# A change to a kernel

A Trainium2 kernel in raw Bass. Each change is traced through the code before it is run; then its result is given, and at the end why.

## The inputs

From the reference program:

~~~python
D_MODEL = 1024
BATCH = 1
SEQ = 512
DEPTH = 1
GRID_W = 64
MIX_WIDTH = D_MODEL
NA_HEADS = 8
NA_WIDTH = MIX_WIDTH // 2
NA_HEAD_DIM = NA_WIDTH // NA_HEADS
NA_WIN_ROWS = 8
NA_WIN_COLS = 16
HG_HEADS = 4
HG_WIDTH = MIX_WIDTH // 4
HG_VAL_DIM = HG_WIDTH // HG_HEADS
HG_KEY_DIM = 64
HG_KWIDTH = HG_HEADS * HG_KEY_DIM
HG_CHUNK = 64
MEM_TOKENS = 256
MEM_HEADS = 4
MEM_WIDTH = MIX_WIDTH // 4
MEM_HEAD_DIM = MEM_WIDTH // MEM_HEADS
IN_SPLITS = (NA_WIDTH, NA_WIDTH, NA_WIDTH,
             HG_KWIDTH, HG_KWIDTH, HG_KWIDTH,
             HG_WIDTH, HG_WIDTH,
             MEM_WIDTH)
IN_WIDTH = sum(IN_SPLITS)
PEER_HEADS = 8
PEER_NKEYS = 128
PEER_TOPK = 16
PEER_QDIM = 256
N_EXPERTS = PEER_NKEYS * PEER_NKEYS
PEER_BLOCK = 128
RMS_EPS = 1e-6
kernel_name = 'hybrid_natten_hgrn2_memxattn_peer_encoder'
_drawn_inputs = setup_inputs
def setup_inputs(seed: int = 0) -> dict:
    key = jax.random.key(seed)
    ks = jax.random.split(key, 16)
    nrm = lambda k, shape, scale: jax.random.normal(k, shape, jnp.float32) * scale
    return {
        'x': nrm(ks[0], (BATCH, SEQ, D_MODEL), 1.0),
        'mem': nrm(ks[1], (BATCH, MEM_TOKENS, D_MODEL), 1.0),
        'attn_norm_g': 1.0 + nrm(ks[2], (DEPTH, D_MODEL), 0.02),
        'w_in': nrm(ks[3], (DEPTH, D_MODEL, IN_WIDTH), D_MODEL ** -0.5),
        'na_rpb': nrm(ks[4], (DEPTH, NA_HEADS, 2 * NA_WIN_ROWS - 1, 2 * NA_WIN_COLS - 1), 0.1),
        'hg_lower_bound': nrm(ks[5], (2, DEPTH + 1, HG_KWIDTH), 0.1),
        'hg_out_norm_g': 1.0 + nrm(ks[6], (DEPTH, HG_WIDTH), 0.02),
        'mem_norm_g': 1.0 + nrm(ks[7], (DEPTH, D_MODEL), 0.02),
        'w_mem_kv': nrm(ks[8], (DEPTH, D_MODEL, 2 * MEM_WIDTH), D_MODEL ** -0.5),
        'w_out': nrm(ks[9], (DEPTH, MIX_WIDTH, D_MODEL), MIX_WIDTH ** -0.5),
        'ffn_norm_g': 1.0 + nrm(ks[10], (DEPTH, D_MODEL), 0.02),
        'peer_w_query': nrm(ks[11], (DEPTH, D_MODEL, PEER_HEADS * PEER_QDIM), D_MODEL ** -0.5),
        'peer_sub_keys': nrm(ks[12], (DEPTH, PEER_HEADS, 2, PEER_NKEYS, PEER_QDIM // 2), (PEER_QDIM // 2) ** -0.5),
        'peer_u': nrm(ks[13], (DEPTH, N_EXPERTS, D_MODEL), D_MODEL ** -0.5),
        'peer_v': nrm(ks[14], (DEPTH, N_EXPERTS, D_MODEL), 0.5),
        'final_norm_g': 1.0 + nrm(ks[15], (D_MODEL,), 0.02),
    }
def setup_inputs(seed=0):
    import zlib
    import numpy as np
    out = dict(_drawn_inputs(seed))
    spreads = {}
    factors = {'hg_out_norm_g': 13.135,
     'mem_norm_g': 5.814,
     'final_norm_g': 8.187,
     'na_rpb': 6.743,
     'ffn_norm_g': 3.519}
    for name, (base, spread) in spreads.items():
        noise = np.random.default_rng([zlib.crc32(name.encode()), seed]).standard_normal(out[name].shape)
        drawn = base * np.exp(spread * noise) if base else spread * noise
        out[name] = __import__('jax').numpy.asarray(drawn.astype(out[name].dtype))
    for name, factor in factors.items():
        out[name] = (out[name] * factor).astype(out[name].dtype)
    return out
~~~

## The kernel

This version passes the check below. Parts that the changes do not touch are left out, as marked.

~~~python
from contextlib import ExitStack
import numpy as np
import concourse.bass as bass
from concourse import mybir
F32 = mybir.dt.float32
F32R = mybir.dt.float32r
U32 = mybir.dt.uint32
ALU = mybir.AluOpType
ACT = mybir.ActivationFunctionType
AX = mybir.AxisListType
P = 128
T, D, MEM = 512, 1024, 256
NT, KD, MT = T // P, D // P, MEM // P
EPS = 1e-6
GRID_W = 64
ROWS = T // GRID_W
NA_HEADS, MEM_HEADS, HG_HEADS, HD = 8, 4, 4, 64
WIN = 16
MAXK = 3 * P
RING_SLOTS = 4
FILL_FIRST = 3
SCALE = float(HD) ** -0.5
# ... lines 23 to 26 left out
HPS = 2
PH, NKEYS, TOPK = 8, 128, 16
NEG = -3.0e38
MASKED = -1.0e30
BANKS = 8
BANK = 512
# ... lines 33 to 35 left out
QEVERY = 3
# ... lines 37 to 41 left out
PICK_LAG = 4
GATES_AT = EARLY_ROUTING - 4
class Tally:
    def __init__(self, sem):
        self.sem, self.n = sem, 0
    def inc(self, ins):
        ins.then_inc(self.sem, 1)
        self.n += 1
        return self.n
# ... lines 51 to 62 left out
    for hp in range(HPS):
# ... lines 64 to 89 left out
def weight_order():
    order = []
    for job in mix_jobs():
        kind, a, b, _ = job
# ... lines 94 to 103 left out
        elif kind == "mq":
            order.append(("z", CT_MQ + a))
        elif kind == "naq":
            order.append(("z", CT_NAQ + a))
        elif kind == "nak":
            order.append(("z", CT_NAK + a))
        elif kind == "nav":
            order.append(("z", CT_NAV + a))
# ... lines 112 to 117 stand in the diff
def mask_parts():
    return [(1, slice(0, MAXK), 0), (0, slice(P, MAXK), MAXK), (NT - 1, slice(0, 2 * P), MAXK + 2 * P)]
def build_mix(nc, dram, keep, psum):
    jobs = mix_jobs()
    at = {job[:3]: n for n, job in enumerate(jobs)}
# ... lines 123 to 131 left out
    keep["spare"] = keep["joint"].enter_context(nc.sbuf_tensor("spare", [P, D], F32))
    with ExitStack() as ctx:
        def sb(name, shape, dt=F32):
            return ctx.enter_context(nc.sbuf_tensor(name, shape, dt))
        def sem(name):
            return ctx.enter_context(nc.semaphore(name))
        ident, hg_out = keep["ident"], keep["hg_out"]
        naq, nak, nav = keep["naq"], keep["nak"], keep["nav"]
        mq, mk, mv = keep["mq"], keep["mk"], keep["mv"]
        xn = sb("xn", [P, NT - 1, D])
# ... lines 142 to 150 left out
        gain_o = sb("gain_o", [P, HPS])
# ... lines 152 to 155 left out
        nvT = sb("nvT", [P, T])
        masks = sb("masks", [P, LEVELS + 1, P])
        halves = sb("halves", [P, P])
        ss = sb("ss", [P, NT + MT])
        std = sb("std", [P, NT + MT])
        rstd = sb("rstd", [P, NT + MT])
        eps = sb("eps", [P, 1])
# ... lines 163 to 176 left out
        oT = mem_sb[:, 0, :].rearrange("p (h t) -> p h t", h=HPS)
# ... lines 178 to 181 left out
        sil = inter[:, 0, 0:2, :]
        QF, KF, QB, KB = range(4)
        s_const, s_mem, s_bias, s_mask = sem("const_in"), sem("mem_in"), sem("bias_in"), sem("mask_in")
        s_x = [sem(f"x_in{i}") for i in range(NT)]
        s_late = sem("late_const_in")
        s_w = [sem(f"w_in{i}") for i in range(WSLOTS)]
        s_sq, s_std, s_rstd, s_xn = sem("sumsq"), sem("std"), sem("rstd"), sem("xn_ready")
# ... lines 189 to 191 left out
        s_dec, s_exp, s_qk = sem("decay_in"), sem("decay_exp"), sem("qk_ready")
# ... lines 193 to 246 left out
        def _(sp):
# ... lines 248 to 251 left out
            for n, (kind, ct) in enumerate(weights):
# ... lines 253 to 257 left out
                src = dram["w_in"][ct] if kind == "z" else dram["w_kv"][ct]
# ... lines 259 to 264 left out
            bias = bias_table(keep)
            done = 0
            for slot in range(WSLOTS - 1):
                heads = slice(done, min(NA_HEADS, (slot + 1) * KD * P // MAXK))
                done = heads.stop
# ... lines 270 to 280 left out
        def _(act):
            for dst, name in consts:
                act.dma_start(dst, dram[name]).then_inc(s_const, 16)
            act.wait_ge(s_rstd, 1)
            act.activation(std[:, 0:1], eps[:, 0:1], ACT.Sqrt).then_inc(s_sq, 1)
            for i in range(NT):
                act.wait_ge(s_x[i], 16)
                act.activation(squares[:, i, :], xn_of(i), ACT.Square, accum_out=ss[:, i:i + 1]).then_inc(s_sq, 1)
            act.wait_ge(s_sq, NT + 1)
            act.activation(std[:, 0:NT], ss[:, 0:NT], ACT.Sqrt, bias=eps[:, 0:1], scale=1.0 / D).then_inc(s_std, 1)
            act.wait_ge(s_mem, 16 * MT)
            for i in range(MT):
                act.activation(dec[:, i, :, :].rearrange("p a t -> p (a t)"), mem_sb[:, i, :], ACT.Square,
                               accum_out=ss[:, NT + i:NT + i + 1]).then_inc(s_sq, 1)
            act.wait_ge(s_sq, NT + MT + 1)
            act.activation(std[:, NT:], ss[:, NT:], ACT.Sqrt, bias=eps[:, 0:1], scale=1.0 / D).then_inc(s_std, 1)
            for dst, name in late_consts:
                act.dma_start(dst, dram[name]).then_inc(s_late, 16)
            act.wait_ge(s_const, 16 * len(consts))
            def empty(key):
                n = at[key]
                act.wait_ge(pe_done, n + 1)
                src = bank(n)
                kind, a, b = key
                if kind == "mT":
                    return act.activation(mT[:, a, :], src[:, 0:MEM], ACT.Identity, scale=gain_m[:, a:a + 1])
                if kind == "e":
                    return act.activation(kk[:, a, b, :], src, ACT.Exp, scale=-1.0)
                if kind == "q":
                    return act.copy(q[:, a, :], src)
                if kind == "iz":
                    if a:
                        act.wait_ge(pe_done, at[("iT", 0, 0)] + 1)
                    return act.copy(nvT[:], src)
                if kind == "iT":
                    return act.copy(v[:, :, a * P:(a + 1) * P], src.rearrange("p (n c) -> p n c", n=NT))
                if kind == "mk":
# ... lines 318 to 331 stand in the diff
                    return act.copy(nav[:, :, a * P:(a + 1) * P], src.rearrange("p (n c) -> p n c", n=NT))
                if kind == "g":
                    return act.copy(gz[:, a, :], src)
                if kind == "x":
                    m = b
# ... lines 337 to 339 left out
                    if 0 < m < NT - 1:
                        act.copy(row[:, 0:m * P], src[:, 0:m * P])
                    if m < NT - 1:
                        return act.copy(row[:, (m + 1) * P:], src[:, (m + 1) * P:])
                    return act.copy(row[:, 0:m * P], src[:, 0:m * P])
                if kind == "ms":
                    return act.activation(orst[:, a, :], src, ACT.Sqrt, bias=eps[:, 0:1])
# ... lines 347 to 349 left out
            def level_exps(hp, lv):
                s = level_step(hp, lv)
                act.wait_ge(s_dec, 4 * (s + 1))
                act.activation(dec[:, s % 2, :, :], dec[:, s % 2, :, :], ACT.Exp).then_inc(s_exp, 1)
            def inter_exps(hp):
                act.wait_ge(s_idec, 2 * (hp + 1))
                if hp == 0:
                    act.activation(ebt[:], arr[:, :, :, :, P], ACT.Exp).then_inc(s_ebt, 1)
                act.activation(inter[:, hp, 1:3, :], inter[:, hp, 1:3, :], ACT.Exp).then_inc(s_iexp, 1)
                act.activation(inter[:, hp, QF, :].rearrange("p (n t) -> p n t", n=NT),
                               arr[:, 0, hp, :, 1:P + 1], ACT.Exp).then_inc(s_iexp, 1)
                act.activation(inter[:, hp, KB, :].rearrange("p (n t) -> p n t", n=NT),
                               arr[:, 1, hp, :, 0:P], ACT.Exp).then_inc(s_iexp, 1)
            def split_w(h):
# ... lines 364 to 366 left out
                act.copy(w_hi[:, h % HALVES, :, :], half_raw(h)).then_inc(s_whi, 1)
# ... lines 368 to 404 left out
        def _(pool):
# ... lines 406 to 458 left out
        def _(dve):
# ... lines 460 to 474 left out
            def empty(key):
                n = at[key]
                dve.wait_ge(pe_done, n + 1)
                src = bank(n)
                kind, a, b = key
                if kind == "hT":
                    dve.wait_ge(s_hhi, a + 1)
                    dve.scalar_tensor_tensor(h_lo[:, a, :], src, gain_a[:, a:a + 1], h_hi[:, a, :].bitcast(F32),
                                             ALU.mult, ALU.subtract).then_inc(dve_ev, 1)
                if kind == "mT":
                    dve.tensor_scalar(mT[:, a, :], src[:, 0:MEM], gain_m[:, a:a + 1], None, ALU.mult).then_inc(dve_ev, 1)
                if kind == "lev":
# ... lines 487 to 490 left out
                    s4 = src.rearrange("p (n t) -> p n t", n=NT)
                    if lv == 0:
                        if h >= 2:
                            dve.wait_ge(pe_done, at[("o", 0, 0)] + 1)
                        dve.tensor_tensor(diag(h), s4, mask, ALU.mult).then_inc(dve_ev, 1)
# ... lines 496 to 498 left out
                if kind == "o":
                    dve.tensor_copy(oT[:, a, :], src).then_inc(dve_ev, 1)
                    dve.wait_ge(dve_ev, emptied[n][1])
                    dve.tensor_tensor(osq[:, a, :], oT[:, a, :], oT[:, a, :], ALU.mult).then_inc(s_osq, 1)
            fin = Tally(s_fin)
            def silu_gate(hp):
                dve.wait_ge(s_sil, 1)
                fin.inc(dve.tensor_scalar(sil[:, hp, :], sil[:, hp, :], 1.0, None, ALU.add))
                dve.wait_ge(s_fin, fin.n)
                fin.inc(dve.reciprocal(sil[:, hp, :], sil[:, hp, :]))
                dve.wait_ge(s_fin, fin.n)
                fin.inc(dve.tensor_tensor(sil[:, hp, :], sil[:, hp, :], gz[:, hp, :], ALU.mult))
            def head_norm(hp):
                await_emptied(dve, ("ms", hp, 0))
                dve.wait_ge(s_late, 16 * len(late_consts))
                fin.inc(dve.reciprocal(orst[:, hp, :], orst[:, hp, :]))
# ... lines 515 to 522 stand in the diff
                    dve.wait_ge(s_qk, 3 * (s - 1))
                X = [arr[:, d, hp, :, 1 - d:P + 1 - d] for d in range(2)]
                dq = halves_of(dec[:, s % 2, 0, :].rearrange("p (n t) -> p n t", n=NT), lv)
                dk = halves_of(dec[:, s % 2, 1, :].rearrange("p (n t) -> p n t", n=NT), lv)
                xf, xb = halves_of(X[0], lv), halves_of(X[1], lv)
                mf, mb = mid_of(0, hp, lv), mid_of(1, hp, lv)
                for dst, a, b in ((dq[:, :, :, 1, :], xf[:, :, :, 1, :], mf), (dq[:, :, :, 0, :], mb, xb[:, :, :, 0, :]),
                                  (dk[:, :, :, 0, :], mf, xf[:, :, :, 0, :]), (dk[:, :, :, 1, :], xb[:, :, :, 1, :], mb)):
                    dve.tensor_tensor(dst, a, b, ALU.subtract).then_inc(s_dec, 1)
# ... lines 532 to 542 left out
            for job in jobs:
                split_next(rest_w, job)
                if job == next(j for j in jobs if j[0] == "e"):
                    dve.wait_ge(s_std, 3)
                    dve.tensor_scalar(lb1[:], lbt[:], 1.0, None, ALU.add).then_inc(s_lb, 1)
                    dve.wait_ge(s_lb, 2)
                    dve.reciprocal(lb[:], lb1[:]).then_inc(s_lb, 1)
                    dve.wait_ge(s_lb, 3)
                    dve.tensor_scalar(lb1[:], lb[:], -1.0, 1.0, ALU.mult, ALU.add).then_inc(s_lb, 1)
# ... lines 552 to 560 left out
                if job[:3] == ("iT", 1, 0):
                    await_emptied(dve, ("e", 1, 1))
                    dve.tensor_scalar(kk[:], kk[:], 1.0, None, ALU.add).then_inc(s_gate, 1)
# ... lines 564 to 592 left out
        def _(pe):
# ... lines 594 to 602 left out
            def project(out, p):
                for second in range(2):
                    h = 2 * p + second
                    await_rest(pe, h)
                    for j in range(KD // 2):
                        k = second * (KD // 2) + j
                        for a, b in ((w_hi, h_hi), (w_hi, h_lo), (w_lo, h_hi)):
                            last = pe.matmul(out, a[:, h % HALVES, j, :], b[:, k, :],
                                             start=(k == 0 and a is w_hi and b is h_hi), stop=(k == KD - 1 and a is w_lo))
                    if not second:
                        last.then_inc(s_half, 1)
                return last
# ... lines 615 to 673 left out
            def cross_pair(n, hp, m):
# ... lines 675 to 677 left out
                for t in others:
                    far = abs(t - m)
                    for side in range(2):
# ... lines 681 to 688 left out
                        last = pe.matmul(bank(n + side)[:, t * P:(t + 1) * P], kt, qt, start=True, stop=True)
# ... lines 690 to 694 left out
            for n, job in enumerate(jobs):
# ... lines 696 to 707 left out
                if n == first_z:
                    await_emptied(pe, ("hT", KD - 1, 0))
                if job[:3] == ("mk", 0, 0):
                    await_emptied(pe, ("mT", KD - 1, 0))
                    await_emptied(pe, ("mT", KD - 2, 0))
# ... lines 713 to 723 stand in the diff
        def sem(name):
            return ctx.enter_context(nc.semaphore(name))
        ident, x_sb, hg_out = keep["ident"], keep["x"], keep["hg_out"]
        h2hi, h2lo = keep["h2hi"], keep["h2lo"]
        naq, nak, nav = keep["naq"], keep["nak"], keep["nav"]
# ... lines 729 to 742 stand in the diff
        eps = sb("eps2", [P, 1])
        gain = sb("gain_f", [P, KD])
        s_x = sem("x_again")
        s_in, s_wo, s_u0 = sem("gain_in"), sem("wout_in"), sem("u_first_in")
        s_score, s_max, s_exp, s_inv, s_prob = (sem("score"), sem("nmax_ready"),
                                                          sem("exp_done"), sem("inv_ready"), sem("prob_ready"))
        s_turned, s_probT, s_pv, s_out, s_bm = (sem("turned"), sem("probT_ready"), sem("pv"), sem("mix_ready"),
                                                sem("bm_ready"))
        s_proj, s_x2, s_sq, s_std, s_rstd, s_h2 = (sem("proj"), sem("x2"), sem("sumsq2"), sem("std2_r"),
                                                   sem("rstd2_r"), sem("h2_ready"))
# ... lines 753 to 845 stand in the diff
                dve.wait_ge(s_score, u + 1)
                if pair < PAIRS_NA:
# ... lines 848 to 859 stand in the diff
            def normalise(u):
                w = width(u)
# ... lines 862 to 922 stand in the diff
                            h = 2 * pair + side
                            v = nav[:, kt, h * HD:(h + 1) * HD]
# ... lines 925 to 966 stand in the diff
    WSLOTS, SSLOTS = 3, 4
    keep["carry"] = ExitStack()
    keep["acts"] = nc.dram_tensor("acts_first", [NKEYS, NKEYS, GATHERED], F32).ap()
    keep["u_hi2"] = keep["carry"].enter_context(nc.sbuf_tensor("u_hi2", [P, 2, KD, P], F32R))
    keep["u_lo2"] = keep["carry"].enter_context(nc.sbuf_tensor("u_lo2", [P, 2, KD, P], F32R))
    with ExitStack() as ctx:
        def sb(name, shape, dt=F32):
            return ctx.enter_context(nc.sbuf_tensor(name, shape, dt))
        def sem(name):
            return ctx.enter_context(nc.semaphore(name))
        ident, chosen, acts = keep["ident"], keep["chosen"], keep["acts"]
# ... lines 978 to 1000 left out
        s_in = sem("keys_in")
# ... lines 1002 to 1009 left out
        s_gin, s_gexp, s_g, s_turn, s_out = (sem("gate_in"), sem("gate_exp"), sem("gate_steps"), sem("chosen_pe"),
# ... lines 1011 to 1021 left out
        def _(sp):
# ... lines 1023 to 1043 left out
        def _(act):
# ... lines 1045 to 1092 left out
        def key_numbers(eng, h):
            for c in range(2):
                dst = pick[:, h % 2, c, :, :].rearrange("p n (s a) -> p n s a", a=TOPK)
# ... lines 1096 to 1108 left out
        def _(pool):
# ... lines 1110 to 1235 left out
def build_gates(nc, dram, keep, psum):
# ... lines 1237 to 1242 left out
    PIECES = 8
# ... lines 1244 to 1246 left out
    with ExitStack() as ctx:
        def sb(name, shape, dt=F32):
            return ctx.enter_context(nc.sbuf_tensor(name, shape, dt))
        def sem(name):
            return ctx.enter_context(nc.semaphore(name))
# ... lines 1252 to 1372 left out
        def _(act):
# ... lines 1374 to 1390 left out
            def store(c, piece):
# ... lines 1392 to 1394 left out
                rows = slice(piece * w, (piece + 1) * w)
# ... lines 1396 to 1412 left out
def build_experts(nc, dram, keep, psum):
# ... lines 1414 to 1418 left out
    VG = 4 * PER
# ... lines 1420 to 1425 left out
    with ExitStack() as ctx:
        def sb(name, shape, dt=F32):
            return ctx.enter_context(nc.sbuf_tensor(name, shape, dt))
        def sem(name):
            return ctx.enter_context(nc.semaphore(name))
        x_sb, gates, acts, iota = keep["x"], keep["gates"], keep["acts"], keep["iota"]
# ... lines 1432 to 1435 left out
        eps = sb("eps4", [P, 1])
# ... lines 1437 to 1447 left out
        rows = sb("rows", [P, VG, D])
        fgain = sb("fgain", [P, D])
        junk = sb("junk", [P, D])
        ss = sb("ss4", [P, NT])
        std = sb("std4", [P, NT])
        rstd = sb("rstd4", [P, NT])
# ... lines 1454 to 1460 left out
        s_out, s_quad = sem("out_pe"), sem("quad_pe")
        s_picked, s_flat, s_index, s_spot, s_coef, s_window = (sem("picked_in"), sem("flat_r"), sem("index_r"),
                                                               sem("spot_in"), sem("coef_r"), sem("window_r"))
        s_acc, s_fg, s_sq, s_std, s_rstd, s_fin, s_store = (sem("acc_r"), sem("fgain_in"), sem("sumsq4"), sem("std4_r"),
# ... lines 1465 to 1488 left out
        def _(sp):
            def load_v(n, s):
                wait(sp, s_vlo, n - E + 1)
                sp.dma_start(v_raw[:, s, :], dram["peer_v"][bass.ds(n, 1), :, :].rearrange("a j d -> j (a d)")).then_inc(s_v[s], 16)
# ... lines 1493 to 1495 left out
            def loads(it, kind):
                for e in range(E):
                    if inside(kind, e, 4):
                        n, s, _ = tile_of(it, e, 4)
                        wait(sp, s_ulo, it * E + e - 1)
                        sp.dma_start(u_raw[:, s, :, :], dram["peer_u"][bass.ds(n, 1), :, :, :]
                                     .rearrange("a p k j -> p (a k) j")).then_inc(s_u[s], 16)
                    if inside(kind, e, 3):
                        n, s, _ = tile_of(it, e, 3)
                        load_v(n, s)
                    if e % 2 == 0 and inside(kind, e, 2):
                        n, s, _ = tile_of(it, e, 2)
                        load_g(n, s // 2)
            sp.dma_start(picked[:], keep["picked"]).then_inc(s_picked, 16)
            load_v(0, 0)
            load_g(0, 0)
            load_v(1, 1)
            load_v(2, 2)
            over_rounds(sp, loads)
# ... lines 1515 to 1521 stand in the diff
        @block.gpsimd
        def _(pool):
            pool.memset(coef[:], 0.0).then_inc(s_coef, 1)
            values = dram["peer_v"].rearrange("i j d -> (i j) d")
            spots = acts.rearrange("i j (t a) -> (i j t) a", a=1)
# ... lines 1527 to 1534 left out
            def gather_rows(r):
                if r == ROUNDS - 1:
                    pool.wait_ge(s_ulo, NKEYS - 2)
                    for j in range(4):
                        t = token(QUADS - 1, j)
                        pool.indirect_dma_start(last_rows[:, j, :], None, values,
# ... lines 1541 to 1555 left out
        def _(act):
            def split_u(n, s, turn):
# ... lines 1558 to 1562 left out
                act.copy(u_hi[:, s % 2, :, :], u_raw[:, s, :, :]).then_inc(s_uhi, 1)
# ... lines 1564 to 1596 left out
        def _(dve):
# ... lines 1598 to 1615 left out
            def accumulate(i, half, bank):
                dst = x_sb[:, i, half * BANK:(half + 1) * BANK]
# ... lines 1618 to 1631 left out
            def body(it, kind):
                for e in range(E):
                    if inside(kind, e, 2):
                        n, s, _ = tile_of(it, e, 2)
                        rest_u(n, s)
                    if kind != "first":
                        half = half_of(it, kind)
# ... lines 1639 to 1656 left out
            for c in range(2):
                half = slice(c * P, (c + 1) * P)
# ... lines 1659 to 1758 left out
def build(nc, dram):
    gates = nc.dram_tensor("gates", [T // CHUNK, NKEYS, NKEYS, CHUNK], F32).ap()
    acts = nc.dram_tensor("acts", [EARLY, NKEYS, T], F32).ap()
    with ExitStack() as ctx:
        def sb(where, name, shape, dt=F32, side=None):
            return where.enter_context(nc.sbuf_tensor(name, shape, dt, side=side))
        psum = ctx.enter_context(nc.psum_tensor("psum", [P, BANKS, BANK], F32))
        keep = {"gates": gates, "acts": acts, "ident": sb(ctx, "ident", [P, P])}
        keep["gates_out"] = [ctx.enter_context(nc.semaphore(f"gates_out{i}")) for i in range(2)]
        with ExitStack() as mixing:
            keep["ring"] = sb(mixing, "wring", [P, RING_SLOTS * KD * P])
            keep["hg_out"] = sb(mixing, "hg_out", [P, HPS, T])
            keep["naq"] = sb(mixing, "naq", [P, 4, T])
            keep["nak"] = sb(mixing, "nak", [P, 4, T])
            keep["nav"] = sb(mixing, "nav", [P, NT, NA_HEADS * HD])
            keep["mq"] = sb(mixing, "mq", [P, 2, T])
# ... lines 1775 to 1815 left out
    dram = {k[3:]: nc.dram_tensor(k, v.shape, F32, kind="ExternalInput").ap() for k, v in arrays.items()}
# ... lines 1817 to 1820 left out
~~~

## The check

Each version is built for the chip and then run in the instruction-level simulator with its race detector on. The run must end, and the outputs must be finite and agree with the reference within bounds. A version can fail by a data race, a semaphore race, a deadlock, NaN or inf, wrong values, a read of memory that it has not written, or a refusal by the build. The simulator fills memory that was never written with NaN and refuses most reads of bytes that still belong to an earlier tile. The race detector takes semaphore waits and drains, with what follows from them, as order. Queue order serves between TensorE's matmuls and transposes, except in the row-tile case below; on another engine it does not order a compute instruction's write after an earlier compute instruction's read, whatever the distance. It also counts as data races, when nothing orders them, two engines on one PSUM bank and 32-partition quadrant, reads included; two matmuls from different row tiles of one tiling mode into one bank and quadrant; and two Pool instructions in which different Q7 cores both read or both write the same 16 partitions, the cores being counted from each operand's start partition. A wait on an engine's compute instruction covers its earlier compute instructions. Most reads of SBUF or PSUM bytes last written under another tensor's name are refused, padding included.

## Change 1, to the kernel above

~~~diff
--- before.py
+++ after.py
@@ -112,6 +112,8 @@
         elif kind == "g":
             order.append(("z", CT_G + a))
     return order
+def columns_of(rows, t):
+    return rows.rearrange("(r c) d -> c r d", c=GRID_W)[t * WIN:(t + 1) * WIN]
 def bias_table(keep):
     return keep["ring"][:, 0:NA_HEADS * MAXK].rearrange("p (h k) -> p h k", h=NA_HEADS)
 NT_MASKS = 3
@@ -318,14 +320,12 @@
                     return act.copy(mk[:], src.rearrange("p (n c) -> p n c", n=2))
                 if kind == "mv":
                     return act.copy(mv[:], src.rearrange("p (n c) -> p n c", n=2))
-                if kind == "mq":
-                    return act.activation(mq[:, a, :], src, ACT.Identity, scale=SCALE)
-                if kind in ("naq", "nak", "nav"):
+                if kind in ("mq", "naq", "nak", "nav"):
                     if kind == "nav":
                         act.wait_ge(pe_done, at[("navT", a - 1, 0) if a else ("iT", 1, 0)] + 1)
-                    dst = {"naq": naq[:, a, :], "nak": nak[:, a, :], "nav": nvT[:]}[kind]
+                    dst = {"mq": mq[:, min(a, 1), :], "naq": naq[:, a, :], "nak": nak[:, a, :], "nav": nvT[:]}[kind]
                     dst, src = dst.rearrange("p (c r) -> p r c", r=ROWS), src.rearrange("p (r c) -> p r c", r=ROWS)
-                    if kind == "naq":
+                    if kind in ("mq", "naq"):
                         return act.activation(dst, src, ACT.Identity, scale=SCALE)
                     return act.copy(dst, src)
                 if kind == "navT":
@@ -515,8 +515,9 @@
                 dve.wait_ge(s_fin, fin.n)
                 fin.inc(dve.tensor_tensor(oT[:, hp, :], oT[:, hp, :], orst[:, hp, :], ALU.mult))
                 dve.wait_ge(s_fin, fin.n)
-                fin.inc(dve.scalar_tensor_tensor(hg_out[:, hp, :], oT[:, hp, :], gain_o[:, hp:hp + 1], sil[:, hp, :],
-                                                 ALU.mult, ALU.mult))
+                by_row = lambda ap: ap.rearrange("p (r c) -> p r c", r=ROWS)
+                fin.inc(dve.scalar_tensor_tensor(hg_out[:, hp, :].rearrange("p (c r) -> p r c", r=ROWS), by_row(oT[:, hp, :]),
+                                                 gain_o[:, hp:hp + 1], by_row(sil[:, hp, :]), ALU.mult, ALU.mult))
             def decays(hp, lv):
                 s = level_step(hp, lv)
                 if s >= 2:
@@ -713,11 +714,13 @@
                 run(n, job[:3]).then_inc(pe_done, 1)
 def build_attention(nc, dram, keep, psum):
     PAIRS_NA, PAIRS = NA_HEADS // 2, (NA_HEADS + MEM_HEADS) // 2
-    UNITS = PAIRS * 2 * NT
-    NA_UNITS = PAIRS_NA * 2 * NT
-    S_SLOTS, T_SLOTS, T_LAG, V_LAG = 6, 4, 4, 6
-    B_SLOTS = 4
+    STEPS = PAIRS * NT
+    UNITS = 2 * STEPS
+    S_SLOTS, T_SLOTS, T_LAG, V_LAG = 6, 4, 4, 3
     MID, EDGE = MAXK, 2 * P
+    TURN_BANK, VALUE_BANK, H2_BANK, PROJ_BANK = 2, 4, 5, 6
+    PIECES = ((4, 5), (0, 1), (2, 3), (6, 7))
+    ADD_AT, SCALE_AT, TURN_AT = 4, 5, 5
     with ExitStack() as ctx:
         def sb(name, shape, dt=F32):
             return ctx.enter_context(nc.sbuf_tensor(name, shape, dt))
@@ -729,14 +732,15 @@
         mq, mk, mv = keep["mq"], keep["mk"], keep["mv"]
         mixT = sb("mixT", [P, PAIRS, T])
         bias = bias_table(keep)
-        bm = sb("bias_masked", [P, B_SLOTS, MID + 2 * EDGE])
+        bm = sb("bias_masked", [P, NA_HEADS, MID + 2 * EDGE])
         prob = sb("prob", [P, S_SLOTS, MAXK])
         probT = sb("probT", [P, T_SLOTS, MAXK])
-        nmax = sb("nmax", [P, UNITS])
-        total = sb("total", [P, UNITS])
-        inv = sb("inv", [P, UNITS])
+        small = keep["ring"][:, NA_HEADS * MAXK:NA_HEADS * MAXK + 3 * UNITS].rearrange("p (n u) -> p n u", n=3)
+        nmax = small[:, 0, :]
+        total = small[:, 1, :]
+        inv = small[:, 2, :]
         w_out = sb("w_out", [P, KD, D])
-        h2 = keep["ring"][:, 0:NT * D].rearrange("p (n d) -> p n d", n=NT)
+        h2 = keep["ring"][:, 0:2 * D].rearrange("p (n d) -> p n d", n=2)
         ss = sb("ss2", [P, NT])
         std = sb("std2", [P, NT])
         rstd = sb("rstd2", [P, NT])
@@ -753,93 +757,107 @@
         s_hT, s_hi, s_lo = sem("h2T_pe"), sem("h2hi_r"), sem("h2lo_r")
         block = ctx.enter_context(nc.Block())
         def unit(u):
-            pair, g, side = u // (2 * NT), (u // 2) % NT, u % 2
+            g, pair, side = u // (2 * PAIRS), (u // 2) % PAIRS, u % 2
             return pair, side, g, (key_tiles(g) if pair < PAIRS_NA else [0, 1])
+        def is_na(u):
+            return unit(u)[0] < PAIRS_NA
         def width(u):
             return P * len(unit(u)[3])
         def rows(side):
             return slice(side * HD, side * HD + HD)
+        def score_bank(u):
+            return (0, 1, PROJ_BANK, PROJ_BANK + 1)[u % 4] if u < 2 * PAIRS else u % 2
+        def score_user(u):
+            return max((v for v in range(u) if score_bank(v) == score_bank(u)), default=None)
+        def tile_at(c, after):
+            t, off = divmod(c - after, PAIRS)
+            return t - 1 if off == 0 and 1 <= t <= NT else None
         @block.sync
         def _(sp):
-            sp.dma_start(x_sb[:], dram["x"].rearrange("(n p) d -> p n d", p=P)).then_inc(s_x, 16)
-            sp.dma_start(gain[:], dram["ffn_norm_g"]).then_inc(s_in, 16)
-            sp.dma_start(w_out[:], dram["w_out"].rearrange("(k p) n -> p k n", p=P)).then_inc(s_wo, 16)
+            for n in range(NT):
+                sp.dma_start(x_sb[:, n, :], columns_of(dram["x"], n)).then_inc(s_x, 16)
+                if n == 0:
+                    sp.dma_start(gain[:], dram["ffn_norm_g"]).then_inc(s_in, 16)
+                    sp.dma_start(w_out[:], dram["w_out"].rearrange("(k p) n -> p k n", p=P)).then_inc(s_wo, 16)
             for n in range(USLOTS):
                 sp.dma_start(keep["u_raw"][:, n, :, :], dram["peer_u"][n]).then_inc(s_u0, 16)
             sp.wait_ge(s_u0, 16 * USLOTS)
+        PARTS = sorted(mask_parts(), key=lambda part: part[0])
         def masked_of(h, g):
-            _, of, start = next(part for part in mask_parts() if part[0] == (g if g in (0, NT - 1) else 1))
-            return bm[:, h % B_SLOTS, start:start + of.stop - of.start], of
-        def masked_bias(eng, h):
-            for g, of, start in mask_parts():
-                wide = slice(start, start + of.stop - of.start)
-                last = eng.tensor_tensor(bm[:, h % B_SLOTS, wide], keep["spare"][:, wide], bias[:, h, of], ALU.add)
-            last.then_inc(s_bm, 1)
+            _, of, start = next(part for part in PARTS if part[0] == (g if g in (0, NT - 1) else 1))
+            return bm[:, h, start:start + of.stop - of.start], of
+        def masked_count(h, g):
+            return (0, 1, 1, 2)[g] * NA_HEADS + h + 1
+        def masked_bias(eng, kind, h):
+            _, of, start = PARTS[kind]
+            wide = slice(start, start + of.stop - of.start)
+            eng.tensor_tensor(bm[:, h, wide], keep["spare"][:, wide], bias[:, h, of], ALU.add).then_inc(s_bm, 1)
         @block.gpsimd
         def _(pool):
-            pool.wait_ge(s_bm, 1)
-            masked_bias(pool, 1)
-            for h in range(2, NA_HEADS):
-                if h >= B_SLOTS:
-                    pool.wait_ge(s_max, 2 * NT * ((h - B_SLOTS) // 2) + 2 * (NT - 1) + h % 2 + 1)
-                masked_bias(pool, h)
-        def turned_h2(i, k):
-            return psum[:, 4 + 2 * (i % 2) + k // 4, (k % 4) * P:(k % 4 + 1) * P]
-        def h2_parts(eng, i):
-            for k in range(KD):
-                if k % 4 == 0 and eng is nc.scalar:
-                    eng.wait_ge(s_hT, 2 * i + k // 4 + 1)
-                src, c = turned_h2(i, k), slice(i * P, (i + 1) * P)
+            pool.wait_ge(s_bm, 2)
+            for kind in range(3):
+                for h in range(2 if kind == 0 else 0, NA_HEADS):
+                    masked_bias(pool, kind, h)
+        def turned_h2(k):
+            return psum[:, H2_BANK, (k % 4) * P:(k % 4 + 1) * P]
+        def h2_parts(eng, t, half):
+            for k in range(4 * half, 4 * half + 4):
+                src, c = turned_h2(k), slice(t * P, (t + 1) * P)
                 if eng is nc.scalar:
+                    if k % 4 == 0:
+                        eng.wait_ge(s_hT, 2 * t + half + 1)
                     eng.activation(h2hi[:, k, c], src, ACT.Identity, scale=gain[:, k:k + 1]).then_inc(s_hi, 1)
                 else:
-                    eng.wait_ge(s_hi, i * KD + (k // 4 + 1) * 4)
+                    if k % 4 == 0:
+                        eng.wait_ge(s_hi, t * KD + 4 * (half + 1))
                     eng.scalar_tensor_tensor(h2lo[:, k, c], src, gain[:, k:k + 1], h2hi[:, k, c].bitcast(F32),
                                              ALU.mult, ALU.subtract).then_inc(s_lo, 1)
+        def parts_at(eng, c):
+            for half in range(2):
+                t = tile_at(c, TURN_AT + 1 + half)
+                if t is not None:
+                    h2_parts(eng, t, half)
         @block.scalar
         def _(act):
             def exps(u):
                 w = width(u)
                 act.wait_ge(s_max, u + 1)
                 dst = prob[:, u % S_SLOTS, 0:w]
-                if u < NA_UNITS:
+                if is_na(u):
                     act.activation(dst, dst, ACT.Exp, bias=nmax[:, u:u + 1], scale=-1.0,
                                    accum_out=total[:, u:u + 1]).then_inc(s_exp, 1)
                 else:
                     act.wait_ge(s_turned, u - S_SLOTS + 1)
-                    act.activation(dst, psum[:, u % 4, 0:w], ACT.Exp, bias=nmax[:, u:u + 1],
+                    act.activation(dst, psum[:, score_bank(u), 0:w], ACT.Exp, bias=nmax[:, u:u + 1],
                                    accum_out=total[:, u:u + 1]).then_inc(s_exp, 1)
             def move_probT(u):
                 w = width(u)
                 act.wait_ge(s_turned, u + 1)
                 if u >= T_SLOTS:
                     act.wait_ge(s_pv, (u - T_SLOTS) // 2 + 1)
-                act.copy(probT[:, u % T_SLOTS, 0:w], psum[:, 4 + u % 2, 0:w]).then_inc(s_probT, 1)
-            def normalise(u):
-                w = width(u)
-                act.wait_ge(s_inv, u + 1)
-                act.activation(prob[:, u % S_SLOTS, 0:w], prob[:, u % S_SLOTS, 0:w], ACT.Identity,
-                               scale=inv[:, u:u + 1]).then_inc(s_prob, 1)
-            for u in range(UNITS + T_LAG):
-                if u < UNITS:
-                    exps(u)
-                if NA_UNITS < u <= UNITS:
-                    normalise(u - 1)
-                if u >= T_LAG:
-                    move_probT(u - T_LAG)
-            act.wait_ge(s_in, 16)
-            for i in range(NT):
-                if i:
-                    h2_parts(act, i - 1)
-                act.wait_ge(s_x2, 2 * (i + 1) + 1)
-                act.activation(h2[:, i, :], x_sb[:, i, :], ACT.Square, accum_out=ss[:, i:i + 1]).then_inc(s_sq, 1)
-                act.wait_ge(s_sq, i + 1)
-                act.activation(std[:, i:i + 1], ss[:, i:i + 1], ACT.Sqrt, bias=eps[:, 0:1], scale=1.0 / D).then_inc(s_std, 1)
-            h2_parts(act, NT - 1)
+                act.copy(probT[:, u % T_SLOTS, 0:w], psum[:, TURN_BANK + u % 2, 0:w]).then_inc(s_probT, 1)
+            for c in range(STEPS + TURN_AT + 3):
+                for u in (2 * c, 2 * c + 1):
+                    if u < UNITS:
+                        exps(u)
+                    if T_LAG <= u < UNITS + T_LAG:
+                        move_probT(u - T_LAG)
+                if c == PAIRS + TURN_AT + 1:
+                    act.wait_ge(s_in, 16)
+                parts_at(act, c)
+                t = tile_at(c, ADD_AT)
+                if t is not None:
+                    if t == 0:
+                        act.wait_ge(s_bm, 3 * NA_HEADS)
+                    act.wait_ge(s_x2, 2 * (t + 1) + 1)
+                    act.activation(h2[:, t % 2, :], x_sb[:, t, :], ACT.Square, accum_out=ss[:, t:t + 1]).then_inc(s_sq, 1)
+                    act.wait_ge(s_sq, t + 1)
+                    act.activation(std[:, t:t + 1], ss[:, t:t + 1], ACT.Sqrt, bias=eps[:, 0:1], scale=1.0 / D).then_inc(s_std, 1)
         @block.vector
         def _(dve):
             dve.memset(eps[:], EPS).then_inc(s_x2, 1)
-            masked_bias(dve, 0)
+            masked_bias(dve, 0, 0)
+            masked_bias(dve, 0, 1)
             def scaled_max(u):
                 pair, side, g, keys = unit(u)
                 w = width(u)
@@ -848,12 +866,13 @@
                     h = 2 * pair + side
                     if u >= S_SLOTS:
                         dve.wait_ge(s_turned, u - S_SLOTS + 1)
-                    dve.wait_ge(s_bm, h + 1)
-                    dve.tensor_tensor_reduce(prob[:, u % S_SLOTS, 0:w], psum[:, u % 4, 0:w], masked_of(h, g)[0], scale=-1.0,
-                                             scalar=-NEG, op0=ALU.add, op1=ALU.min,
+                    dve.wait_ge(s_bm, masked_count(h, g))
+                    dve.tensor_tensor_reduce(prob[:, u % S_SLOTS, 0:w], psum[:, score_bank(u), 0:w], masked_of(h, g)[0],
+                                             scale=-1.0, scalar=-NEG, op0=ALU.add, op1=ALU.min,
                                              accum_out=nmax[:, u:u + 1]).then_inc(s_max, 1)
                 else:
-                    dve.tensor_reduce(nmax[:, u:u + 1], psum[:, u % 4, 0:w], AX.X, ALU.max, negate=True).then_inc(s_max, 1)
+                    dve.tensor_reduce(nmax[:, u:u + 1], psum[:, score_bank(u), 0:w], AX.X, ALU.max,
+                                      negate=True).then_inc(s_max, 1)
             def invert(u):
                 dve.wait_ge(s_exp, u + 1)
                 dve.reciprocal(inv[:, u:u + 1], total[:, u:u + 1]).then_inc(s_inv, 1)
@@ -862,61 +881,62 @@
                 dve.wait_ge(s_inv, u + 1)
                 dve.tensor_scalar(prob[:, u % S_SLOTS, 0:w], prob[:, u % S_SLOTS, 0:w], inv[:, u:u + 1], None,
                                   ALU.mult).then_inc(s_prob, 1)
-            def move_out(pair):
-                dve.wait_ge(s_pv, NT * (pair + 1))
-                src = psum[:, 6 + pair % 2, :]
-                if pair < PAIRS_NA:
-                    dve.tensor_copy(mixT[:, pair, :].rearrange("p (r c) -> p r c", r=ROWS),
-                                    src.rearrange("p (c r) -> p r c", r=ROWS)).then_inc(s_out, 1)
-                else:
-                    dve.tensor_copy(mixT[:, pair, :], src).then_inc(s_out, 1)
-            for u in range(UNITS + V_LAG + 1):
-                if u < UNITS:
-                    scaled_max(u)
-                if 1 <= u <= UNITS:
-                    invert(u - 1)
-                    if u <= NA_UNITS:
+            def move_out(c):
+                g, pair = divmod(c, PAIRS)
+                dve.wait_ge(s_pv, c + 1)
+                dve.tensor_copy(mixT[:, pair, g * P:(g + 1) * P],
+                                psum[:, VALUE_BANK, 0:P]).then_inc(s_out, 1)
+            for c in range(STEPS + TURN_AT + 3):
+                if 0 <= c - V_LAG - 1 < STEPS:
+                    move_out(c - V_LAG - 1)
+                for u in (2 * c, 2 * c + 1):
+                    if u < UNITS:
+                        scaled_max(u)
+                    if 1 <= u <= UNITS:
+                        invert(u - 1)
                         normalise(u - 1)
-                done = u - V_LAG
-                if done >= 1 and done % (2 * NT) == 0:
-                    move_out(done // (2 * NT) - 1)
-            dve.wait_ge(s_x, 16)
-            for i in range(NT):
-                for n in (2 * i, 2 * i + 1):
-                    half = slice((n % 2) * BANK, (n % 2) * BANK + BANK)
-                    dve.wait_ge(s_proj, n + 1)
-                    dve.tensor_tensor(x_sb[:, i, half], psum[:, n % 4, :], x_sb[:, i, half], ALU.add).then_inc(s_x2, 1)
-                if i:
-                    h2_parts(dve, i - 1)
-                dve.wait_ge(s_std, i + 1)
-                dve.reciprocal(rstd[:, i:i + 1], std[:, i:i + 1]).then_inc(s_rstd, 1)
-                dve.wait_ge(s_rstd, i + 1)
-                dve.tensor_scalar(h2[:, i, :], x_sb[:, i, :], rstd[:, i:i + 1], None, ALU.mult).then_inc(s_h2, 1)
-            h2_parts(dve, NT - 1)
+                t = tile_at(c, ADD_AT)
+                if t is not None:
+                    if t == 0:
+                        dve.wait_ge(s_x, 16 * NT)
+                    for half in range(2):
+                        wide = slice(half * BANK, (half + 1) * BANK)
+                        dve.wait_ge(s_proj, 2 * t + half + 1)
+                        dve.tensor_tensor(x_sb[:, t, wide], psum[:, PROJ_BANK + half, :], x_sb[:, t, wide],
+                                          ALU.add).then_inc(s_x2, 1)
+                t = tile_at(c, SCALE_AT)
+                if t is not None:
+                    dve.wait_ge(s_std, t + 1)
+                    dve.reciprocal(rstd[:, t:t + 1], std[:, t:t + 1]).then_inc(s_rstd, 1)
+                    dve.wait_ge(s_rstd, t + 1)
+                    dve.tensor_scalar(h2[:, t % 2, :], x_sb[:, t, :], rstd[:, t:t + 1], None, ALU.mult).then_inc(s_h2, 1)
+                parts_at(dve, c)
         @block.tensor
         def _(pe):
             def scores(u):
                 pair, side, g, keys = unit(u)
                 w, r = width(u), rows(side)
-                if u >= 4:
-                    pe.wait_ge(s_max if u - 4 < NA_UNITS else s_exp, u - 3)
+                v = score_user(u)
+                if v is not None:
+                    pe.wait_ge(s_max if is_na(v) else s_exp, v + 1)
                 if pair < PAIRS_NA:
                     q, k = naq[r, pair, g * P:(g + 1) * P], nak[r, pair, keys[0] * P:keys[0] * P + w]
                 else:
                     q, k = mq[r, pair - PAIRS_NA, g * P:(g + 1) * P], mk[r, pair - PAIRS_NA, :]
-                pe.matmul(psum[:, u % 4, 0:w], q, k, start=True, stop=True).then_inc(s_score, 1)
+                pe.matmul(psum[:, score_bank(u), 0:w], q, k, start=True, stop=True).then_inc(s_score, 1)
             def turn(u):
                 pe.wait_ge(s_prob, u + 1)
                 if u >= 2:
                     pe.wait_ge(s_probT, u - 1)
                 for j in range(len(unit(u)[3])):
-                    last = pe.transpose(psum[:, 4 + u % 2, j * P:(j + 1) * P], prob[:, u % S_SLOTS, j * P:(j + 1) * P], ident[:])
+                    last = pe.transpose(psum[:, TURN_BANK + u % 2, j * P:(j + 1) * P],
+                                        prob[:, u % S_SLOTS, j * P:(j + 1) * P], ident[:])
                 last.then_inc(s_turned, 1)
             def values(c):
                 pair, _, g, keys = unit(2 * c)
                 pe.wait_ge(s_probT, 2 * c + 2)
-                if c % NT == 0 and pair >= 2:
-                    pe.wait_ge(s_out, pair - 1)
+                if c:
+                    pe.wait_ge(s_out, c)
                 for j, kt in enumerate(keys):
                     for side in range(2):
                         if pair < PAIRS_NA:
@@ -925,42 +945,54 @@
                         else:
                             h = 2 * (pair - PAIRS_NA) + side
                             v = mv[:, kt, h * HD:(h + 1) * HD]
-                        last = pe.matmul(psum[rows(side), 6 + pair % 2, g * P:(g + 1) * P], v,
+                        last = pe.matmul(psum[rows(side), VALUE_BANK, 0:P], v,
                                          probT[:, (2 * c + side) % T_SLOTS, j * P:(j + 1) * P],
                                          start=(j == 0), stop=(j == len(keys) - 1))
                 last.then_inc(s_pv, 1)
-            for c in range((UNITS + V_LAG) // 2):
-                if 2 * c < UNITS:
+            def project(t, piece):
+                if piece == 0:
+                    if t:
+                        pe.wait_ge(s_x2, 2 * t + 1)
+                    else:
+                        pe.wait_ge(s_wo, 16)
+                        pe.wait_ge(s_exp, 2 * PAIRS)
+                for k in PIECES[piece]:
+                    if k in (4, 5):
+                        src = hg_out[:, k - 4, :]
+                    else:
+                        pair = k if k < 4 else k - 2
+                        pe.wait_ge(s_out, PAIRS * t + pair + 1)
+                        src = mixT[:, pair, :]
+                    for half in range(2):
+                        last = pe.matmul(psum[:, PROJ_BANK + half, :], src[:, t * P:(t + 1) * P],
+                                         w_out[:, k, half * BANK:(half + 1) * BANK],
+                                         start=(k == PIECES[0][0]), stop=(k == PIECES[-1][-1]))
+                        if k == PIECES[-1][-1]:
+                            last.then_inc(s_proj, 1)
+            def turn_h2(t, half):
+                pe.wait_ge(s_h2, t + 1)
+                if t or half:
+                    pe.wait_ge(s_lo, KD * t + 4 * half)
+                for k in range(4 * half, 4 * half + 4):
+                    last = pe.transpose(turned_h2(k), h2[:, t % 2, k * P:(k + 1) * P], ident[:])
+                last.then_inc(s_hT, 1)
+            for c in range(STEPS + TURN_AT + 2):
+                if c < STEPS:
                     scores(2 * c)
                     scores(2 * c + 1)
                 if T_LAG <= 2 * c < UNITS + T_LAG:
                     turn(2 * c - T_LAG)
                     turn(2 * c - T_LAG + 1)
-                if 2 * c >= V_LAG:
-                    values(c - V_LAG // 2)
-            pe.wait_ge(s_wo, 16)
-            pe.wait_ge(s_out, PAIRS)
-            pe.wait_ge(s_probT, UNITS)
-            def turn_h2(i):
-                pe.wait_ge(s_h2, i + 1)
-                if i >= 2:
-                    pe.wait_ge(s_lo, (i - 1) * KD)
-                for k in range(KD):
-                    last = pe.transpose(turned_h2(i, k), h2[:, i, k * P:(k + 1) * P], ident[:])
-                    if k % 4 == 3:
-                        last.then_inc(s_hT, 1)
-            for n in range(2 * NT):
-                i, half = n // 2, slice((n % 2) * BANK, (n % 2) * BANK + BANK)
-                if n >= 4:
-                    pe.wait_ge(s_x2, n - 4 + 2)
-                for k in range(KD):
-                    src = hg_out[:, k - 4, :] if k in (4, 5) else mixT[:, k if k < 4 else k - 2, :]
-                    last = pe.matmul(psum[:, n % 4, :], src[:, i * P:(i + 1) * P], w_out[:, k, half],
-                                     start=(k == 0), stop=(k == KD - 1))
-                last.then_inc(s_proj, 1)
-                if n % 2 == 0 and n:
-                    turn_h2(i - 1)
-            turn_h2(NT - 1)
+                if 0 <= c - V_LAG < STEPS:
+                    values(c - V_LAG)
+                for piece in range(len(PIECES)):
+                    t = tile_at(c, piece)
+                    if t is not None:
+                        project(t, piece)
+                for half in range(2):
+                    t = tile_at(c, TURN_AT + half)
+                    if t is not None:
+                        turn_h2(t, half)
     keep["joint"].close()
 def build_routing(nc, dram, keep, psum):
     HC = 2 * PH
@@ -1515,7 +1547,7 @@
             sp.dma_start(fgain[:], dram["final_norm_g"].to_broadcast([P, D])).then_inc(s_fg, 16)
             for i, t in enumerate(ORDER):
                 sp.wait_ge(s_fin, 2 * i + 2)
-                sp.dma_start(dram["out"][t * P:(t + 1) * P, :], x_sb[:, t, :]).then_inc(s_store, 16)
+                sp.dma_start(columns_of(dram["out"], t), x_sb[:, t, :]).then_inc(s_store, 16)
             sp.wait_ge(s_store, 16 * NT)
         def token(q, j):
             return q // 32 * P + j * 32 + q % 32
~~~

### Trace

1. Hunks in diff order.
 - `columns_of`: a DRAM view of columns t*16..t*16+15, shape [16, 8, D].
 - The `mq` evacuation joins the column-major path, and `hg_out` is written column-major.
 - Constants: STEPS=24, UNITS=48, V_LAG=3, banks 2-3 turn, 4 values, 5 h2, 6-7 projection.
 - `bm` grows to 8 heads. `nmax`, `total` and `inv` move into the ring. `h2` shrinks to two slots.
 - Units run g-major. x arrives in four DMAs. The masks are made by kind (`s_bm`).
 - ACT, DVE and PE loops are merged over c, with projection and h2 work inside them. Mem normalisation moves from ACT to DVE.
 - The output DMA goes through `columns_of`.

2. Token order. `rearrange("(r c) d -> c r d")` puts column c, row r at position c*8+r. `naq`, `nak` and now `mq` use `"p (c r) -> p r c"` against `(r c)`, both [P, 8, 64]. `mq[:, min(a, 1), :]` guards only the eager dictionary, since a reaches 3 for naq. `hg_out` receives the same permutation, and all three inputs are [P, 8, 64]. Does an un-permuted consumer remain? `move_out` copies straight for all pairs, x_sb rows are column-major, and the output is stored through the same view. The FFN works token by token. The orders agree.

3. DMA operands. x_sb[:, n, :] is [128, 1024] and the DRAM side is [16, 8, 1024]: both hold 131072 elements in the same flat order. The partition side steps only through dim 0, and the split dim is on DRAM, as the Trainium skill's DMA page requires. The printed lines do not show whether the builder wants equal ranks; this stays a residual risk. Four DMAs share `s_x`, but the only wait is for 64, the complete total.

4. Ring layout. The ring has 4096 floats. Bias takes 0:3072, `small` takes 3072:3216, and `h2` takes 0:2048. `small` overlaps neither, and each column is written (nmax by DVE, total by ACT, inv by DVE) before it is read. Can `h2` overwrite bias while masks are being made? ACT waits `s_bm` at 3*8=24 before its first square. The increments are 2 (DVE) + 6 + 8 + 8 (Pool) = 24, so every bias read is finished.

5. Mask counts. PARTS sorted gives g=0, 1, 3. `masked_count` is h+1, 8+h+1, 8+h+1, 16+h+1. Pool starts after `s_bm` reaches 2, so the count follows one fixed order. Unit 12 (g=1, h=0) waits 9, which is Pool's first kind-1 head. The mask width of 896 fits `spare` at 1024. Pool touches SBUF only. No mask slot is reused, so the removed `s_max` wait had nothing left to guard.

6. Score banks. Units 0-11 use 0, 1, 6, 7; later ones use u%2. Unit 12's last user is 8 (mem, pair 4), so it waits `s_exp` 9. Unit 14's user is 12 (NA): `s_max` 13. Unit 47's user is 45 (mem): `s_exp` 46, and that exp itself waited for `s_max`, so both readers are done. Row tiles: banks 0 and 6 always take side 0, and 1 and 7 side 1, so no two score row tiles share a bank. `project(0, 0)` takes banks 6 and 7 after `s_exp` 12, which covers both readers of units 0-11.

7. Probability slots. An NA max writes prob[u%6] after `s_turned` u-5, meaning turn(u-6) is done; a mem exp carries the same wait. DVE normalises unit u after `s_inv` u+1, which follows `s_exp`. Is `s_prob` still complete? `normalise` runs for u-1 from 0 to 47 on DVE alone, giving 48 increments in order. In DVE trip c=24 u=48 handles unit 47, and u=49 is excluded.

8. probT and turn banks. turn(u) waits `s_probT` u-1, so bank 2+u%2 has been emptied of unit u-2. move_probT(u) waits `s_pv` (u-4)//2+1; for u=20 that is 9, values(8), the last reader of slot 0. values(c) waits `s_probT` 2c+2.

9. Value bank 4. values(c) waits `s_out` c, so the previous copy is finished. The two sides write quadrants 0-1 and 2-3, so each `start` clears only its own quadrants under the PSUM page's rule. The per-quadrant has_written bits do not mix.

10. Projection groups. The order is k=4, 5, 0, 1, 2, 3, 6, 7: start at k=4 and stop at k=7 in each of banks 6 and 7. Between the pieces PE writes banks 0-5 only, because score units are by then above 11. `project(1, 0)` waits `s_x2` 3 = memset + two adds, so banks 6-7 are drained. Piece 3 of tile 0 waits `s_out` 6.

11. h2 chain. Add t=0 is at c=10, scale at 11, PE turns at 11 and 12, parts at 12 and 13. turn_h2(0,1) waits `s_lo` 4; turn_h2(1,0) waits 8. DVE parts wait for all four of the half's `s_hi`, so ACT and DVE do not read bank 5 together; the `gain` read follows ACT's `s_in` wait at c=12. Slot t%2 is rewritten for t=2 after `s_proj` 5-6, which PE completes after turn_h2(0,·).

12. Deadlock, c=12. PE: scores 24 and 25 need max 22-23 or exp (trip 11); turns 20-21 need normalise (trips 10 and 11); values(9) needs `s_out` 9, DVE's first act of trip 12, whose values(8) was in PE trip 11. project(1,0) needs the trip-10 adds. turn_h2(0,1) needs DVE parts at the end of trip 12, which need scores 24-25, exps and ACT's parts on `s_hT` 1. ACT's move_probT(20) and (21) need turns PE issued earlier in trip 12. No cycle appears. In trip 11 turn_h2(0,0) needs the DVE scale, whose `s_std` came from ACT trip 10 and whose score work needs only PE work issued before it.

13. Last trips. project t=3 runs at c=24..27; piece 3 needs `s_out` 24, from DVE trip 27 after values(23) in PE trip 26. Add is at 28, scale at 29, turns at 29 and 30 (PE range ends at 30), parts at 30 and 31 (ACT and DVE ranges end at 31). Negative c-after gives t below 1 and no tile.

14. Space. `bm` grows by 4*896*4 = 14336 B, and 3*48*4 = 576 B is freed. The printed tensors come to about 191.5 KiB before `u_raw`, whose USLOTS is in a left-out line, so the total cannot be formed. This is a second residual risk.

15. Forecast. No race, cycle or ordering error follows from the printed lines. The riskiest new access is the h2 square over the bias table, closed by `act.wait_ge(s_bm, 3 * NA_HEADS)`; next is the projection into score banks 6-7, closed by `pe.wait_ge(s_exp, 2 * PAIRS)`. What remains is a build refusal over space or DMA shape, which no printed line establishes. A pass is expected.

Verdict before the run: it passes the check (chance of passing: 80 in 100).

### Result

The version passed the check. It also gave the right result on a Trainium2 chip.

## Why change 1 passed

A near version failed with a data race:

~~~text
PsumBankConflict: PSUM bank conflict (core 0): DVE READ(psum) and the earlier PE WRITE(psum) both use PSUM bank 4, partitions 0-31, and nothing orders them: the earlier instruction is PE instruction #919 and engine DVE is only synchronized with PE instructions through #912.
Prior Instruction I-2972 :  PE Matmult out=[dt.float32@psum_set+2176:[[4096, 64], [1, 128]]] in=[dt.float32@probT_set+896:[[1536, 128], [1, 128]], dt.float32@nav_set+640:[[2048, 128], [1, 64]]] start_tensor_calc=False stop_tensor_calc=True tile_size=(128, 64) tile_position=(0, 0) 
[cut]
~~~

From that version to this one:

~~~diff
--- before.py
+++ after.py
@@ -886,6 +886,8 @@
                 dve.wait_ge(s_pv, c + 1)
                 dve.tensor_copy(mixT[:, pair, g * P:(g + 1) * P],
-                                psum[:, VALUE_BANK, (c % 4) * P:(c % 4 + 1) * P]).then_inc(s_out, 1)
+                                psum[:, VALUE_BANK, 0:P]).then_inc(s_out, 1)
             for c in range(STEPS + TURN_AT + 3):
+                if 0 <= c - V_LAG - 1 < STEPS:
+                    move_out(c - V_LAG - 1)
                 for u in (2 * c, 2 * c + 1):
                     if u < UNITS:
@@ -894,6 +896,4 @@
                         invert(u - 1)
                         normalise(u - 1)
-                if 0 <= c - V_LAG - 1 < STEPS:
-                    move_out(c - V_LAG - 1)
                 t = tile_at(c, ADD_AT)
                 if t is not None:
@@ -936,6 +936,6 @@
                 pair, _, g, keys = unit(2 * c)
                 pe.wait_ge(s_probT, 2 * c + 2)
-                if c >= 4:
-                    pe.wait_ge(s_out, c - 3)
+                if c:
+                    pe.wait_ge(s_out, c)
                 for j, kt in enumerate(keys):
                     for side in range(2):
@@ -946,5 +946,5 @@
                             h = 2 * (pair - PAIRS_NA) + side
                             v = mv[:, kt, h * HD:(h + 1) * HD]
-                        last = pe.matmul(psum[rows(side), VALUE_BANK, (c % 4) * P:(c % 4 + 1) * P], v,
+                        last = pe.matmul(psum[rows(side), VALUE_BANK, 0:P], v,
                                          probT[:, (2 * c + side) % T_SLOTS, j * P:(j + 1) * P],
                                          start=(j == 0), stop=(j == len(keys) - 1))
~~~

The place most easily broken is value bank 4: PE writes it once per (g, pair) and DVE copies it out each time. `if c: pe.wait_ge(s_out, c)` holds `values(c)` until `move_out(c - 1)` has finished reading. `dve.wait_ge(s_pv, c + 1)` holds the copy until `values(c)` has completed. The two strictly alternate, so one 128-column slot is enough.

The near version rotated four column slots and waited only `if c >= 4`, for `s_out` at c - 3. That guards reuse of columns, not the bank. Its message decodes to `values(1)`: offset 2176 = 2048 + 128 is bank 4, slot 1. `probT` offset 896 = 2·384 + 128 is slot 2, j = 1. `nav` offset 640 = 512 + 128 is kt = 1, h = 2. With c = 1 there was no `s_out` wait. The DVE read is `move_out(0)`: only `move_out` reads bank 4 on DVE, and every later one waits for `s_pv` 2 or more, which covers `values(1)`. `move_out(0)` waits only for `s_pv` 1. The `scaled_max(9)` before it waited for `s_score` 10, and PE issues `scores(9)` before `values(1)`, so neither wait reaches #919. Different columns did not help.

The deciding rule is in the check and the message. The Trainium skill's PSUM page agrees: two engines on one bank and 32-partition quadrant collide whatever the address. The passing version also ran correctly on the chip.

The trace in hindsight. The forecast was right. Step 9 decided it: "values(c) waits `s_out` c, so the previous copy is finished." It did not state the other half, DVE's `s_pv` wait, or say that the wait must cover the whole bank. Step 15 named the `h2` square over the bias table as the riskiest access, not bank 4. Step 2's "all three inputs are [P, 8, 64]" is wrong in its wording: the output, `oT` and `sil` have that shape, while the input `gain_o[:, hp:hp + 1]` is [P, 1]. Recounted values hold: 24 mask increments, `s_x2` 3 before `project(1, 0)`, `s_out` 24 before the last piece. Step 14 was wrong to call its 191.5 KiB the sum of the printed tensors: it rested partly on left-out allocations, such as those of `h2hi`, `mk` and `mv`. The pass settles its space doubt and step 3's doubt about the DMA shapes: the build accepts both.

To carry over. When a change packs results that one engine writes and another copies out into a shared PSUM bank, check that waits separate every write from every read of that bank and quadrant. Rotating the columns protects the data slots, not the bank.
